# A change to a kernel

A Trainium2 kernel in Tile. Each change is traced through the code before it is run; then its result is given, and at the end why.

## The inputs

From the reference program:

~~~python
D_MODEL = 1024
BATCH = 1
SEQ = 1024
DEPTH = 1
HEAD_DIM = 64
W_FOX = (D_MODEL * 3 // 8) // HEAD_DIM * HEAD_DIM
N_HEADS_FOX = W_FOX // HEAD_DIM
CONV_CH = D_MODEL // 4
W_DIL = D_MODEL - W_FOX - CONV_CH
N_HEADS_DIL = W_DIL // HEAD_DIM
DILATION_PAIRS = ((128, 1), (512, 4), (2048, 16))
CONV_K = 31
FFN_CONV_K = 3
D_FF = ((8 * D_MODEL // 3 + 127) // 128) * 128
Q_BLOCK = 128
EPS = 1e-6
OFF_QA = 0
OFF_KA = OFF_QA + W_FOX
OFF_VA = OFF_KA + W_FOX
OFF_FA = OFF_VA + W_FOX
OFF_QB = OFF_FA + N_HEADS_FOX
OFF_KB = OFF_QB + W_DIL
OFF_VB = OFF_KB + W_DIL
OFF_GV = OFF_VB + W_DIL
OFF_GG = OFF_GV + CONV_CH
N_IN = OFF_GG + CONV_CH
kernel_name = 'hybrid_fox_dilated_conformer_convffn'
_first_inputs = setup_inputs
_narrow_inputs = setup_inputs
~~~

The reference program's inputs, by name, type and shape:

~~~text
x: float32 [1, 1024, 1024]
ln1_g: float32 [1, 1024]
w_in: float32 [1, 1024, 2822]
b_forget: float32 [1, 6]
g_out_fox: float32 [1, 384]
g_out_dil: float32 [1, 384]
conv_w: float32 [1, 31, 256]
conv_b: float32 [1, 256]
cnorm_g: float32 [1, 256]
cnorm_b: float32 [1, 256]
w_o: float32 [1, 1024, 1024]
ln2_g: float32 [1, 1024]
w_up: float32 [1, 1024, 5632]
ffn_conv_w: float32 [1, 3, 5632]
ffn_conv_b: float32 [1, 5632]
w_down: float32 [1, 2816, 1024]
g_final: float32 [1024]
~~~

## The kernel

This version passes the check below. Parts that the changes do not touch are left out, as marked.

~~~python
from itertools import chain
from contextlib import ExitStack, nullcontext
import concourse.bass as bass
import concourse.tile as tile
from concourse import mybir
from concourse._compat import with_exitstack
F32 = mybir.dt.float32
F32R = mybir.dt.float32r
BF16 = mybir.dt.bfloat16
AF = mybir.ActivationFunctionType
ALU = mybir.AluOpType
PSUM = bass.MemoryType.PSUM
P = 128
S = 1024
D = 1024
DT = D // P
NT = S // P
HALF = 512
NFOX = 6
NPAIR = 3
DFF = 2816
NFF = DFF // P
EPS = 1e-6
BIG = 1e30
WS = (2, 2, 0.6, 2, 0.6, 2, 0.6, 2)
WT = (1.4, 1.0, 1.8, 1.4, 1.4, 1.4, 2.2, 0.2)
TOTAL = sum(WS) + sum((n // 2 + 1) * w for n, w in enumerate(WT))
# ... lines 28 to 40 stand in the diff
C_FB = C_FW + 3 * 44
C_BF = C_FB + 44
N_PAR = C_BF + NFOX
@with_exitstack
def hybrid_trunk(ctx: ExitStack, tc: tile.TileContext, xT, par, win, wvf, wo, wup, wdn,
                 tri, ident, dtab, outT):
    nc = tc.nc
    V, A, G, T = nc.vector, nc.scalar, nc.gpsimd, nc.tensor
    cp = ctx.enter_context(tc.tile_pool(name="cp", bufs=1))
    wp = ctx.enter_context(tc.tile_pool(name="wp", bufs=4))
    ap_ = ctx.enter_context(tc.tile_pool(name="ap", bufs=16))
    dram = ctx.enter_context(tc.tile_pool(name="dram", bufs=1, space=bass.MemoryType.DRAM))
    A.preload_act_table_set("natural_log_exp_and_others")
    prm = cp.tile([P, N_PAR], F32, name="prm")
    onf = cp.tile([P, P], F32, name="onf")
    V.memset(onf, 1.0)
    epst = cp.tile([P, 1], F32, name="epst")
    V.memset(epst, EPS)
    def ln_exp_set():
        tc.keep_in_program_order(A.preload_act_table_set("natural_log_exp_and_others"))
    def col(c):
        return prm[:, c:c + 1]
    def act_tile(name, dt=F32R):
        return ap_.tile([P, S], dt, tag="act", name=name, bufs=16)
    def pair_tile(name, shape=None, dt=F32R):
        return ap_.tile(shape or [P, S], dt, tag="pair", name=name, bufs=8)
    def load_w(src, kt, name, hi_eng=None, lo_eng=None):
        with tc.high_priority():
            raw = wp.tile([P, 4, P], F32, tag="raw", name=f"raw_{name}", bufs=2)
            nc.sync.dma_start(raw[:, 0:kt, :], src)
            hi = wp.tile([P, 4, P], F32R, tag="wh", name=f"wh_{name}", bufs=3)
            lo = wp.tile([P, 4, P], F32R, tag="wl", name=f"wl_{name}", bufs=3)
            if hi_eng is G:
                G.tensor_scalar(hi[:, 0:kt], raw[:, 0:kt], 1.0, 0.0, op0=ALU.mult, op1=ALU.add)
            elif hi_eng is V:
                V.tensor_copy(hi[:, 0:kt], raw[:, 0:kt])
            else:
                A.copy(hi[:, 0:kt], raw[:, 0:kt])
            (lo_eng or G).tensor_sub(lo[:, 0:kt], raw[:, 0:kt], hi[:, 0:kt].bitcast(F32))
        return [(hi[:, j, :], lo[:, j, :]) for j in range(kt)]
    def load_chunk(src, kt, name, **kw):
        w = []
        for k0 in range(0, kt, 4):
            n = min(4, kt - k0)
            w += load_w(src[:, k0:k0 + n, :], n, f"{name}_{k0}", **kw)
        return w
    def mm3(ps, w, x, sl, first, last, **kw):
        wh, wl = w
        xh, xl = x
        T.matmul(ps, lhsT=wh, rhs=xh[:, sl], start=first, stop=False, **kw)
        T.matmul(ps, lhsT=wh, rhs=xl[:, sl], start=False, stop=False, **kw)
        T.matmul(ps, lhsT=wl, rhs=xh[:, sl], start=False, stop=last, **kw)
    def mm_gen(ps, ws, xs, sl):
        n = len(ws)
        for i in range(n):
            mm3(ps, ws[i], xs[i], sl, i == 0, i == n - 1)
            yield
    def drain(gen):
        for _ in gen:
            pass
    def mm_all(ps, ws, xs, sl):
        drain(mm_gen(ps, ws, xs, sl))
    def colsum(ps, *srcs):
        for n, o in enumerate(srcs):
            T.matmul(ps, lhsT=onf, rhs=o, start=n == 0, stop=n == len(srcs) - 1)
    def rsqrt(out, ps, n_mean, v, t):
        A.activation(t, ps, AF.Ln, scale=1.0 / n_mean, bias=epst)
        V.tensor_scalar(v, ps, -0.5 / n_mean, -0.5 * EPS, op0=ALU.mult, op1=ALU.add)
        A.activation(out, t, AF.Exp, scale=-0.5)
        V.tensor_mul(t, out, out)
        V.tensor_mul(t, t, v)
        V.scalar_tensor_tensor(out, t, 1.5, out, op0=ALU.add, op1=ALU.mult)
    HS = [slice(0, HALF), slice(HALF, S)]
    xh_ = [[], []]
    def X(e, i, sl=slice(0, HALF)):
        return xh_[i][e // 2][:, e % 2, sl]
    YORD = (6, 7, 0, 1, 2, 3, 4, 5)
    with ExitStack() as cb_:
        bp = cb_.enter_context(tc.tile_pool(name="bp", bufs=1))
        g1c = bp.tile([P, DT], F32, name="g1c")
        A.dma_start(g1c, par[:, C_LN1:C_LN1 + DT])
        A.dma_start(prm, par)
        idf = bp.tile([P, P], F32, name="idf")
        trf = bp.tile([P, P], F32, tag="tr", name="trf", bufs=1)
        idb = [bp.tile([P, P], BF16, name=f"idb{r}") for r in range(2)]
        mkb = [bp.tile([P, P], BF16, name=f"mkb{r}") for r in range(2)]
        ps1 = cb_.enter_context(tc.tile_pool(name="ps1", bufs=2, space=PSUM))
        def sp_tile(name, shape=None, dt=F32):
            return bp.tile(shape or [P, S], dt, tag="sp", name=name, bufs=6)
        def y_tile(name):
            return bp.tile([P, S], F32, tag="y", name=name, bufs=4)
        def mm_ps(name):
            return ps1.tile([P, HALF], F32, tag="mm", name=name, bufs=2)
        def s_ps(name):
            return ps1.tile([P, HALF], F32, tag="sc", name=name, bufs=5)
        def pt_ps(name):
            return ps1.tile([P, HALF], F32, tag="sc", name=name, bufs=5)
        def half_rsqrt(out, ps, n_mean, name):
            v = bp.tile([P, HALF], F32, tag="ph", name=f"{name}v", bufs=2)
            t = bp.tile([P, HALF], F32, tag="pl", name=f"{name}t", bufs=2)
            rsqrt(out, ps, n_mean, v, t)
        order = (12, 14, 13, 15)
        xs = []
        acc = bp.tile([P, S], F32, tag="cbA", name="xacc", bufs=1)
        wq = [[], []]
        gps = [[mm_ps("gv0a"), mm_ps("gv0b")], [s_ps("gg0a"), s_ps("gg0b")]]
        sq = None
        for k in range(DT):
            xr = sp_tile(f"xr{k}")
            xh, xl = act_tile(f"xh{k}"), act_tile(f"xl{k}")
            parts = HS if k == 0 else [slice(0, S)]
            for n, sl in enumerate(parts):
                with tc.high_priority():
                    nc.sync.dma_start(xr[:, sl], xT[k][:, sl])
                if k in (0, 4):
                    for c in range(2) if k else (n,):
                        wq[c] += load_w(win[order[c]][:, k:k + 4, :], 4, f"w{order[c]}_{k}", hi_eng=None if k else V, lo_eng=V)
            for sl in parts:
                A.activation(xh[:, sl], xr[:, sl], AF.Identity, scale=g1c[:, k:k + 1])
                V.scalar_tensor_tensor(xl[:, sl], xr[:, sl], g1c[:, k:k + 1], xh[:, sl].bitcast(F32),
                                       op0=ALU.mult, op1=ALU.subtract)
            xs.append((xh, xl))
            for c in range(2):
                for i in range(2):
                    mm3(gps[c][i], wq[c][k], xs[k], HS[i], k == 0, k == DT - 1)
            if k == 0:
                A.activation(acc, xr, AF.Square)
            else:
                if k % 2 == 1:
                    sq = bp.tile([P, 2, S], F32, tag="VS", name=f"sq{k}", bufs=3)
                A.activation(sq[:, k % 2], xr, AF.Square)
                V.tensor_add(acc, acc, sq[:, k % 2])
        nc.sync.dma_start(idf, ident)
        nc.sync.dma_start(trf, tri)
        r1b = cp.tile([P, S], F32, tag="rb", name="r1b", bufs=1)
        for i in range(2):
            ps = pt_ps(f"r1ps{i}")
            colsum(ps, acc[:, HS[i]])
            half_rsqrt(r1b[:, HS[i]], ps, D, f"r1{i}")
        for r in range(2):
            for to in range(2):
                src, dst = slice(64 * r, 64 * r + 64), slice(64 * to, 64 * to + 64)
                V.tensor_copy(idb[r][dst], idf[src])
                V.tensor_scalar(mkb[r][dst], trf[src], -BIG, BIG, op0=ALU.mult, op1=ALU.add)
        r1c = bp.tile([P, NT], F32, name="r1c")
        rps = pt_ps("r1cps")
        for t in range(NT):
            T.transpose(rps[:, 32 * t:32 * t + 32], r1b[0:32, P * t:P * t + P], idf[0:32, 0:32])
# ... lines 189 to 216 left out
        def between(gen, taps, every):
            for n, x in enumerate(gen):
# ... lines 219 to 222 left out
        for g in range(4):
            raw = sp_tile(f"wvr{g}", [P, 2, 390])
            nc.sync.dma_start(raw, wvf[g])
            hi = pair_tile(f"wvh{g}", [P, 2, 390])
            lo = pair_tile(f"wvl{g}", [P, 2, 390])
            A.copy(hi, raw)
            (G if g % 2 else V).tensor_sub(lo, raw, hi.bitcast(F32))
            wv += [(hi[:, j, :], lo[:, j, :]) for j in range(2)]
        fg = bp.tile([P, NT, NFOX], F32, name="fg")
        VS = [bp.tile([P, NT, 4, 64], F32R, tag="VS", name=f"VS{p}", bufs=3) for p in range(NPAIR)]
        gate_mul(0)
        taps = conv_taps(0)
        for t in range(NT):
            ps = (s_ps if t % 2 else mm_ps)(f"vps{t}")
            sl = slice(P * t, P * t + P)
            for k in range(DT):
                (wh, wl), (xh, xl) = wv[k], xs[k]
                T.matmul(ps[:, 0:390], lhsT=xh[:, sl], rhs=wh, start=k == 0, stop=False)
                T.matmul(ps[:, 0:390], lhsT=xh[:, sl], rhs=wl, start=False, stop=False)
                T.matmul(ps[:, 0:390], lhsT=xl[:, sl], rhs=wh, start=False, stop=k == DT - 1)
            vf = bp.tile([P, 390], F32, tag="ev", name=f"vf{t}", bufs=2)
            A.activation(vf, ps[:, 0:390], AF.Identity, scale=r1c[:, t:t + 1])
            for p in range(NPAIR):
                src = vf[:, P * p:P * p + P].rearrange("p (h d) -> p h d", d=64)
                A.copy(VS[p][:, t, 0::3, :], src)
                G.tensor_sub(VS[p][:, t, 1:3, :], src, VS[p][:, t, 0::3, :].bitcast(F32))
            G.tensor_add(fg[:, t, :], vf[:, 384:390], prm[:, C_BF:C_BF + NFOX])
            for _ in range(2):
                next(taps)
        def proj_q(pr, out):
# ... lines 253 to 255 left out
            for i in range(2):
                ps = mm_ps(f"qps{pr}_{i}")
                yield from mm_gen(ps, w, xs, HS[i])
                qs = bp.tile([P, HALF], F32, tag="ev", name=f"qs{pr}_{i}", bufs=2)
# ... lines 260 to 351 left out
                row = bp.tile([8, P], F32, tag="tr", name=f"row{pr}_{f}", bufs=1)
# ... lines 353 to 376 left out
            def values(i, h, m, av, phl):
                for kk in range(2):
                    kt = 2 * m + kk
                    vt = VSp[:, kt, 2 * h:2 * h + 2, :].rearrange("p f d -> p (f d)")
                    full = m < i or kk == 0
                    o = av[:, 0:256] if full else av[:, P:256]
                    r = slice(256 * kk, 256 * kk + 256 if full else 384)
                    T.matmul(o, lhsT=vt, rhs=phl[0][:, r], start=kt == 0, stop=False)
                    T.matmul(o, lhsT=vt, rhs=phl[1][:, r], start=False, stop=kt == 2 * i + 1)
            def finish(i, h, m, av, phl):
                values(i, h, m, av, phl)
                if m < i:
                    return
                ro = slice(64 * h, 64 * h + 64)
                rx = slice(64 - 64 * h, 128 - 64 * h)
                tmp = bp.tile([P, 256], F32, tag="yt", name=f"yt{pr}_{i}_{h}", bufs=1)
                with tc.high_priority():
                    A.copy(tmp[ro], av[rx])
                    V.tensor_add(y[ro, 256 * i:256 * i + 256], av[ro], tmp[ro])
                if (i % 2, h) == (1, 1):
                    todo.pop()()
                    divide(i)()
                    a.get("half", lambda i: None)(i // 2)
# ... lines 400 to 429 left out
        at = {pr: {} for pr in range(6)}
# ... lines 431 to 434 left out
        ab, z, t2, pl_ = small("lf_a"), small("lf_z"), small("lf_t"), small("lf_p")
        V.tensor_scalar(ab, fgv, -1.0, None, op0=ALU.mult)
        V.tensor_tensor(ab, ab, fgv, op=ALU.min)
        A.activation(z, ab, AF.Exp)
        V.tensor_scalar(t2, z, 2.0, None, op0=ALU.add)
# ... lines 440 to 445 left out
        V.scalar_tensor_tensor(pl_, pl_, 1.0, z, op0=ALU.add, op1=ALU.mult)
        V.tensor_scalar(ab, fgv, 0.0, None, op0=ALU.min)
# ... lines 448 to 467 left out
            t = cp.tile([P, S], F32, tag="rb2", name=f"cb{h}", bufs=1) if h % 2 else \
# ... lines 469 to 474 left out
            def add():
                both.append(bp.tile([P, HALF], F32, tag="ev", name=f"cs{i}", bufs=2))
                G.tensor_add(both[0], yc[0][:, HS[i]], yc[1][:, HS[i]])
# ... lines 478 to 515 left out
        def split(dst, src, g=None, halves=(0, 1)):
# ... lines 517 to 545 left out
        def after(gen, acts):
            for n, _ in enumerate(gen):
                yield
                if n in acts:
                    acts[n]()
# ... lines 551 to 555 left out
            acc = cp.tile([P, S], F32, tag="rb2", name="rfacc", bufs=1)
# ... lines 557 to 586 left out
                        r2b_.append(cp.tile([P, S], F32, tag="rb", name="r2b", bufs=1))
        drain(between(proj_q(0, at[0]), taps, 2))
        st["cd"] = decay_sums()
        at[0]["V"] = VS[0]
        drain(between(proj_k(0, at[0]), taps, 2))
        def start(pr):
            fox = pr < 3
            y = cp.tile([P, S], F32, tag="rb2", name="y4", bufs=1) if pr == 4 else y_tile(f"y{pr}")
# ... lines 595 to 602 left out
            def ahead():
                if pr < 5:
                    drain(fills[pr])
                    mains[pr + 1] = start(pr + 1)
                    for _ in range(AHEAD[1] if pr else 1):
                        yield next(mains[pr + 1])
# ... lines 609 to 634 left out
        ps = pt_ps("r2ps0")
# ... lines 636 to 640 left out
    fp = ctx.enter_context(tc.tile_pool(name="fp", bufs=1, reuse_waits="tile"))
    ps2 = ctx.enter_context(tc.tile_pool(name="ps2", bufs=8, space=PSUM, reuse_waits="tile"))
    def bank(name):
        return ps2.tile([P, HALF], F32, tag="up", name=name, bufs=8)
    def cb_tile(name, shape=None, dt=F32):
        return fp.tile(shape or [P, 2, HALF], dt, tag="cb", name=name, bufs=12)
    def x_tile(name):
        return fp.tile([P, 2, HALF], F32, tag="x", name=name, bufs=4)
    def ur_tile(name, shape=None):
        return fp.tile(shape or [P, S], F32, tag="ur", name=name, bufs=2)
    ring = []
    START = "RwwwwRw"
    def raw_tile(name, shape=None):
        ring.append(START[len(ring)] if len(ring) < len(START) else ring[-7])
        if ring[-1] == "R":
            return wp.tile(shape or [P, 4, P], F32, tag="raw", name=name, bufs=2)
        return fp.tile(shape or [P, 4, P], F32, tag="rw2", name=name, bufs=5)
    tb = [x_tile(f"tb{k}") for k in range(4)]
    sq2 = ur_tile("sq2", [P, 2, HALF])
    r2vt = cp.tile([P, 2, HALF], F32, tag="rb2", name="r2vt", bufs=1)
# ... lines 661 to 666 left out
    def comb_low():
        if low:
            low.pop()()
    def comb_split(b, k, src):
        t = half_pair(f"{b}_{k}", place[b, k], F32R)
        A.copy(t[:, 0, :], src)
        comb_low()
        def f():
# ... lines 675 to 701 stand in the diff
    def wsplit(j, n, t, nk=4, eng=G, later=None):
        with tc.high_priority():
            wcount[0] += 1
            pool, tag, b = (fp, "x", 1) if wcount[0] % 4 == 0 else (wp, "", 3)
            hi = pool.tile([P, 4, P], F32R, tag=f"{tag}wh", name=f"wh{j}_{n}", bufs=b)[:, 0:nk]
            lo = pool.tile([P, 4, P], F32R, tag=f"{tag}wl", name=f"wl{j}_{n}", bufs=b)[:, 0:nk]
            A.copy(hi, t)
            f = lambda: eng.tensor_sub(lo, t, hi.bitcast(F32))
            if later is None:
                f()
# ... lines 712 to 722 stand in the diff
        pool = max(free, key=lambda p: free[p])
        assert free[pool] > 0
        free[pool] -= 1
        if pool == "a":
# ... lines 727 to 764 stand in the diff
        A.activation(cc, ur, AF.Identity, scale=col(wc + 2), bias=col(C_FB + NFF * v + j))
    def conv_tap(j, ur, cc, v, d):
        wc = C_FW + 3 * (NFF * v + j)
        V.scalar_tensor_tensor(cc[:, d:], ur[:, 0:S - d], col(wc + 2 - d), cc[:, d:],
                               op0=ALU.mult, op1=ALU.add)
    def cg_tile(j):
        return cp.tile([P, S], F32, tag="rb", name=f"cg{j}", bufs=1)
    def cv_tile(j):
# ... lines 773 to 780 stand in the diff
        b11, b12, b21, b22 = b1[:, 0], b1[:, 1], b2[:, 0], b2[:, 1]
        tiles = []
        def diffs():
            nc.sync.dma_start(td[p][:, 0, :], b11)
            nc.sync.dma_start(td[p][:, 5:7, :], b2)
            tiles.extend((x_tile(f"ta{p}"), x_tile(f"tb{p}")))
            ta, tb = tiles
            V.tensor_sub(ta[:, 1], b22, b12)
            V.tensor_sub(tb[:, 0], b12, b11)
        def sums():
            ta, tb = tiles
            V.tensor_add(ta[:, 0], ta[:, 1], b11)
# ... lines 793 to 811 stand in the diff
    ur, gated, tail = {}, {}, {}
    def after(j, n, new=None):
        urg, urv = ur[j]
        if n == 0:
            gated[j] = (new or cg_tile)(j), cv_tile(j)
        cg, cv = gated[j]
        if n == 0:
            conv_first(j, urv, cv, 1)
            conv_tap(j, urv, cv, 1, 1)
        elif n == 1:
            conv_first(j, urg, cg, 0)
            conv_tap(j, urv, cv, 1, 2)
        elif n == 2:
            conv_tap(j, urg, cg, 0, 1)
        elif n == 3:
            conv_tap(j, urg, cg, 0, 2)
        elif n == 4:
# ... lines 829 to 835 stand in the diff
            raw[j, b] = raw_tile(f"a{b}_{j}")
            nc.sync.dma_start(raw[j, b], src)
        def wsums(j, n):
            a11, a12, a21, a22 = (raw.get((j, b)) for b in (11, 12, 21, 22))
            if n == 1:
                raw[j, "s1"] = raw_tile(f"s1_{j}")
                V.tensor_add(raw[j, "s1"], a21, a22)
            elif n == 2:
                raw[j, "s2"] = raw_tile(f"s2_{j}")
                V.tensor_sub(raw[j, "s2"], raw[j, "s1"], a11)
            elif n == 3:
                V.tensor_sub(a21, a11, a21)
            else:
                raw[j, "s4"] = raw_tile(f"s4_{j}")
                V.tensor_sub(raw[j, "s4"], a12, raw[j, "s2"])
# ... lines 851 to 855 left out
        def evict(j, k):
            if k == 0:
                M[j, "u1"] = cp.tile([P, HALF], F32, tag="rb2", name=f"u1_{j}", bufs=1)
                A.copy(M[j, "u1"], M[j, "A"])
            elif k == 2:
                ur[j] = [None, ur_tile(f"urv{j}")]
                A.copy(ur[j][1][:, HS[0]], M[j, "A"])
            elif k == 3:
                h0 = ur[j][1][:, HS[0]]
                V.tensor_add(h0, M[j, 7], h0)
                V.tensor_sub(h0, h0, M[j, 4])
            elif k == 4:
                h1 = ur[j][1][:, HS[1]]
                A.copy(h1, M[j, "A"])
                V.tensor_add(h1, M[j, 7], h1)
            elif k == 5:
                ur[j][0] = ur_tile(f"urg{j}")
                V.tensor_add(ur[j][0][:, HS[0]], M[j, 2], M[j, "u1"])
            elif k == 6:
                A.copy(ur[j][0][:, HS[1]], M[j, "A"])
# ... lines 876 to 887 left out
        for j in range(FIRST, n_last):
            nxt = j + 1 < n_last
            for k, n in enumerate(SORD):
# ... lines 891 to 907 left out
                if nxt and k == 3:
                    wsums(j + 1, 1)
                if nxt and k == 4:
                    wsums(j + 1, 2)
                if nxt and k == 5:
                    load(j + 1, 12)
                    wsums(j + 1, 3)
                prep(g + FRONT)
                if k < 4:
                    after(j - 1, k + 1)
                if k >= 4 and tail.get(j - 1):
                    tail[j - 1].pop(0)()
                if k == 6:
# ... lines 921 to 958 stand in the diff
    acc2 = r2b[:, HS[1]]
    g1 = [half_pair(f"g1_{k}", "c") for k in range(4)]
    b11, b21 = [[tb[k][:, r, :] for k in range(4)] for r in range(2)]
    b12, b22 = [[g1[k][:, r, :] for k in range(4)] for r in range(2)]
    def slot_load(s):
        j, i, q = slots[s]
        src = wo[i][:, 4:8] if j == "o" else wup[j + NFF * (q % 2)][:, 4 * (q // 2):4 * (q // 2) + 4]
        raws[s] = raw_tile(f"d{s}")
        nc.sync.dma_start(raws[s], src)
    def slot_prep(s):
        ws_[s] = wsplit("s", s, raws.pop(s), eng=G if s < 11 else V, later=later)
    def slot_mm(s):
        j, i, q = slots[s]
        w = ws_.pop(s)
# ... lines 973 to 978 left out
        else:
            if j == 3 and q < 2:
                ps_[j, q + 4] = bank(f"p{j}_{q + 4}")
            prod(ps_[j, q % 2 + (4 if j == 3 else 0)], 5 if q < 2 else 3, w,
                 first=j == 3 and q < 2, skip_group_check=True)
    def slot_evict(s):
# ... lines 985 to 993 left out
        if (i, q) == (0, 2):
            ur[j] = [ur_tile(f"ur{j}_{c}") for c in range(2)] if j != 1 else \
                [cp.tile([P, S], F32, tag="rb2", name="ur1g", bufs=1), cb_tile("ur1v", [P, S])]
# ... lines 997 to 1008 left out
                def f(r=r, b=b, k=k):
                    scaled(b[k], 4 * r + k, 0)
                    comb_split(("b11", "b21")[r], k, b[k])
# ... lines 1012 to 1019 left out
            def f(k=k):
                scaled(b12[k], k, 1)
                V.tensor_sub(b12[k], b12[k], b11[k])
                comb_split("t1", k, b12[k])
            yield 0, 3, f
        for k in range(4):
            def f(k=k):
                scaled(b22[k], 4 + k, 1)
                comb_split("b22", k, b22[k])
# ... lines 1029 to 1078 left out
        for first, gens in ((0, [combos(0)]), (0, [combos(1)]), (21, [conv_value(0), combos(2)]),
                            (0, [conv_gate(0)]), (24, [conv_value(1), conv_end(0)]), (0, [combos(3)]),
                            (24, [conv_gate(1)]), (25, [conv_end(1)]), (0, [stored(1)]), (32, [conv_value(2)]),
                            (32, [conv_gate(2)]), (34, [conv_end(2)]), (35, [late()]), (35, [pro_steps()])):
# ... lines 1083 to 1085 left out
                def f(gen=gen, got=got):
                    got.append(next(gen, None))
                    return got[0]
# ... lines 1089 to 1095 left out
    def spread():
        todo = jobs_()
# ... lines 1098 to 1113 left out
        for s in range(len(slots)):
# ... lines 1115 to 1122 left out
            if n < len(slots):
                slot_prep(n)
                units -= n >= 11
                if n + FRONT < len(slots):
                    slot_load(n + FRONT)
            else:
                units = work(99)
                assert job is None
                next(pro)
            units = work(units)
            while later:
                later.pop(0)()
        assert job is None
        slot_evict(len(slots) - 1)
# ... lines 1137 to 1248 stand in the diff
    import concourse.bacc as bacc
    from concourse.bass_utils import run_bass_kernel_spmd
    def arr(a):
        return np.asarray(a, dtype=np.float32)
# ... lines 1253 to 1258 left out
    blocks = [wi[:, 0:384], wi[:, 384:768], wi[:, 1158:1542], wi[:, 1542:1926],
              wi[:, 2310:2566], wi[:, 2566:2822], wi[:, 1926:2310]]
    win = chunks(np.concatenate(blocks, axis=1))
    wvf = np.ascontiguousarray(wi[:, 768:1158].reshape(4, 2, P, 390).transpose(0, 2, 1, 3))
# ... lines 1263 to 1269 stand in the diff
        cols(conv_b), cols(cnorm_g), cols(cnorm_b),
        arr(conv_w)[0].T.reshape(2, P, 31).transpose(1, 0, 2).reshape(P, 62),
        arr(ffn_conv_w)[0].T.reshape(44, P, 3).transpose(1, 0, 2).reshape(P, 132),
        cols(ffn_conv_b),
        np.broadcast_to(arr(b_forget)[0], (P, NFOX)),
    ], axis=1)
    xT = np.ascontiguousarray(arr(x)[0].T.reshape(DT, P, S))
    idx = np.arange(P)
    tri = (idx[:, None] <= idx[None, :]).astype(np.float32)
    delta = (S - P) + idx[:, None] - np.arange(S)[None, :]
    mult = ((delta >= 0) & (delta <= 128)).astype(np.int64) \
        + ((delta >= 0) & (delta <= 512) & (delta % 4 == 0)) \
        + ((delta >= 0) & (delta <= 2048) & (delta % 16 == 0))
    dtab = np.where(mult > 0, -np.log(np.maximum(mult, 1)), BIG).astype(np.float32)
    ins = dict(xT=xT, par=np.ascontiguousarray(par), win=win, wvf=wvf, wo=wo, wup=wup, wdn=wdn,
               tri=tri, ident=np.eye(P, dtype=np.float32), dtab=dtab)
    nc = bacc.Bacc("TRN2", target_bir_lowering=False, num_devices=1)
    aps = {k: nc.dram_tensor(f"in_{k}", v.shape, F32, kind="ExternalInput").ap() for k, v in ins.items()}
    aps["outT"] = nc.dram_tensor("outT", (DT, P, S), F32, kind="ExternalOutput").ap()
# ... lines 1289 to 1292 left out
~~~

## The check

Each version is built for the chip and then run in the instruction-level simulator with its race detector on. The run must end, and the outputs must be finite and agree with the reference within bounds. A version can fail by a data race, a semaphore race, a deadlock, NaN or inf, wrong values, a read of memory that it has not written, or a refusal by the build. The simulator fills memory that was never written with NaN and refuses most reads of bytes that still belong to an earlier tile. Tile gives a tile its slot at its first write; tiles of one tag take their slots in the order in which the code first writes them, while other ready work may be reordered; a deadlock over slots is found when the kernel is built. The race detector takes semaphore waits and drains, with what follows from them, as order. Queue order serves between TensorE's matmuls and transposes, except in the row-tile case below; on another engine it does not order a compute instruction's write after an earlier compute instruction's read, whatever the distance. It also counts as data races, when nothing orders them, two engines on one PSUM bank and 32-partition quadrant, reads included; two matmuls from different row tiles of one tiling mode into one bank and quadrant; and two Pool instructions in which different Q7 cores both read or both write the same 16 partitions, the cores being counted from each operand's start partition. A wait on an engine's compute instruction covers its earlier compute instructions. Most reads of SBUF or PSUM bytes last written under another tensor's name are refused, padding included.

## Change 1, to the kernel above

~~~diff
--- before.py
+++ after.py
@@ -28,13 +28,9 @@
 AHEAD = (3, 1, 1), 2
 F1 = (9, 12, 14, 18, 21, 23, 27, 30)
 F3 = (2, 4, 6, 14, 1, 6, 10)
-FE = (0, 6, 6, 5)
-ORD = (1, 6, 7, 5, 4, 2, 3)
-UORD = (1, 6, 5, 3, 2, 7, 4)
-PARTS = ((0, 1, 2), (3, 4, 5), (6, 7, 8))
+DORD = (1, 7, 6, 4, 2, 5, 3)
+PARTS = ((0, 1, 2, 3), (4, 5, 6, 7), (8, 9, 10))
 NPR = sum(len(g) for g in PARTS)
-LAST = 2 * NPR
-NL = NFF - LAST
 C_LN1, C_LN2, C_GF, C_GFOX, C_GDIL = 0, 8, 16, 24, 27
 C_CB, C_CNG, C_CNB, C_CW = 30, 32, 34, 36
 C_FW = C_CW + 62
@@ -675,27 +671,6 @@
             V.tensor_sub(t[:, 1, :], src, t[:, 0, :].bitcast(F32))
             comb[b, k] = t
         low.append(f)
-    def wsum(j, src=None, n=4):
-        if src is None:
-            src = {11: wup[j][:, 0:4], 12: wup[j][:, 4:8],
-                   21: wup[NFF + j][:, 0:4], 22: wup[NFF + j][:, 4:8]}
-        def tile_(name):
-            return raw_tile(f"{name}_{j}")[:, 0:n]
-        def block(b):
-            t = tile_(f"a{b}")
-            nc.sync.dma_start(t, src[b])
-            return t
-        with tc.high_priority():
-            a11, a21, a22 = block(11), block(21), block(22)
-            s1 = tile_("s1")
-            V.tensor_add(s1, a21, a22)
-            s2 = tile_("s2")
-            V.tensor_sub(s2, s1, a11)
-            V.tensor_sub(a21, a11, a21)
-            a12 = block(12)
-            s4 = tile_("s4")
-            V.tensor_sub(s4, a12, s2)
-        return {1: a11, 2: a12, 3: s4, 4: a22, 5: s1, 6: s2, 7: a21}
     PROD = {1: "b11", 2: "b21", 3: "b22", 4: "t4", 5: "t1", 6: "t2", 7: "t3"}
     FULL = slice(0, HALF)
     wcount = [0]
@@ -712,11 +687,11 @@
             else:
                 later.append(f)
         return [(hi[:, k, :], lo[:, k, :]) for k in range(nk)]
-    def prod(ps, n, w, x=None, first=True, **kw):
+    def prod(ps, n, w, x=None, first=True, sl=FULL, **kw):
         x = x or [comb[PROD[n], k] for k in range(4)]
         x = [(t[:, 0, :], t[:, 1, :]) for t in x]
         for k in range(len(w)):
-            mm3(ps, w[k], x[k], FULL, first and k == 0, k == len(w) - 1, **kw)
+            mm3(ps, w[k], x[k], sl, first and k == 0, k == len(w) - 1, **kw)
     free = {"a": 0, "c": 0}
     place = {(b, k): "c" if b in ("t2", "t3", "t4") else "a" for b in PROD.values() for k in range(4)}
     def slot_tile(name, shape, dt=F32):
@@ -727,38 +702,6 @@
             return ap_.tile(shape, dt, tag="act", name=name, bufs=16), pool
         return cb_tile(name, shape, dt), pool
     td = [dram.tile([P, 7, HALF], F32, tag=f"td{p}", name=f"td{p}") for p in range(NPR)]
-    hd = [dram.tile([P, S], F32, tag=f"hd{p}", name=f"hd{p}") for p in range(NL)]
-    def up(j, then):
-        ws = wsum(j)
-        urg, urv = ur_tile(f"urg{j}"), ur_tile(f"urv{j}")
-        sc = cp.tile([P, 2, HALF], F32, tag="rb2", name=f"sc{j}", bufs=1)
-        u1, u2 = sc[:, 0, :], sc[:, 1, :]
-        h0, h1, g0, g1 = urv[:, HS[0]], urv[:, HS[1]], urg[:, HS[0]], urg[:, HS[1]]
-        M = {}
-        rules = [
-            (1, (), lambda: A.copy(u1, M[1])),
-            (2, (0,), lambda: V.tensor_add(g0, M[2], u1)),
-            (6, (0,), lambda: V.tensor_add(u2, M[6], u1)),
-            (5, (2,), lambda: V.tensor_add(h1, M[5], u2)),
-            (3, (3,), lambda: V.tensor_add(g1, M[3], h1)),
-            (7, (2,), lambda: V.tensor_add(h0, M[7], u2)),
-            (5, (4, 5), lambda: V.tensor_add(h1, M[5], h0)),
-            (4, (6,), lambda: V.tensor_sub(h0, h0, M[4])),
-        ]
-        done = set()
-        def evict():
-            for n, (m, need, f) in enumerate(rules):
-                if n not in done and m in M and done.issuperset(need):
-                    f()
-                    done.add(n)
-        for n in UORD:
-            w = wsplit(j, n, ws[n])
-            M[n] = bank(f"m{n}_{j}")
-            prod(M[n], n, w)
-            evict()
-            then(n)
-        assert len(done) == len(rules)
-        return urg, urv
     cvs = {}
     def conv_first(j, ur, cc, v):
         wc = C_FW + 3 * (NFF * v + j)
@@ -773,8 +716,6 @@
         cvs[j] = x_tile(f"cv{j}")
         return cvs[j].rearrange("p i s -> p (i s)")
     def store(j):
-        if j >= LAST:
-            return [lambda: nc.sync.dma_start(hd[j - LAST], cvs[j].rearrange("p i s -> p (i s)"))]
         if j % 2 == 0:
             return []
         p, b1, b2 = j // 2, cvs.pop(j - 1), cvs.pop(j)
@@ -793,19 +734,9 @@
             nc.sync.dma_start(td[p][:, 1:3, :], ta)
         def rest():
             ta, tb = tiles
-            G.tensor_sub(tb[:, 1], ta[:, 0], b21)
+            G.tensor_sub(tb[:, 1], b21, ta[:, 0])
             nc.sync.dma_start(td[p][:, 3:5, :], tb)
         return [diffs, sums, rest]
-    def gate(j, urg, urv):
-        cg, cv = cg_tile(j), cv_tile(j)
-        for ur, cc, v in ((urg, cg, 0), (urv, cv, 1)):
-            conv_first(j, ur, cc, v)
-            for d in (1, 2):
-                conv_tap(j, ur, cc, v, d)
-        A.activation(cg, cg, AF.Silu)
-        V.tensor_mul(cv, cv, cg)
-        for f in store(j):
-            f()
     SORD = (1, 4, 6, 7, 5, 2, 3)
     FIRST, FRONT = 4, 3
     NP = len(SORD)
@@ -829,7 +760,7 @@
             A.activation(cg, cg, AF.Silu)
             V.tensor_mul(cv, cv, cg)
             tail[j] = store(j)
-    def pipeline(n_last):
+    def pipeline(n_last, hook):
         hl, M, raw = {}, {}, {}
         def load(j, b):
             src = {11: wup[j][:, 0:4], 12: wup[j][:, 4:8], 21: wup[NFF + j][:, 0:4], 22: wup[NFF + j][:, 4:8]}[b]
@@ -921,38 +852,101 @@
                     after(j, 0)
                     if nxt:
                         wsums(j + 1, 4)
-        evict(n_last - 1, 6)
-        for n in range(1, 5):
-            after(n_last - 1, n)
-        for f in tail[n_last - 1]:
-            f()
-    hc = {}
-    jobs = [(g, n, p) for g in range(len(PARTS)) for n in ORD for p in PARTS[g]]
-    loaded = {}
-    def feed():
-        while jobs and sum(free.values()):
-            g, n, p = jobs.pop(0)
-            i = ORD.index(n)
-            c = (i + 1) // 2
-            if (p, c) not in loaded:
-                t = loaded[p, c] = x_tile(f"tr{p}_{c}")
-                if c:
-                    nc.sync.dma_start(t, td[p][:, 2 * c - 1:2 * c + 1, :])
-                else:
-                    nc.sync.dma_start(t[:, 0], td[p][:, 0, :])
-            src = loaded[p, c][:, (i + 1) % 2 if c else 0]
-            t, pool = slot_tile(f"hc{p}_{n}", [P, 2, HALF], F32R)
-            hc[p, n] = t, pool
-            A.copy(t[:, 0, :], src)
-            (V if (i + p) % 3 else G).tensor_sub(t[:, 1, :], src, t[:, 0, :].bitcast(F32))
-    def release(n):
-        for k in range(4):
-            free[place[PROD[n], k]] += 1
-        feed()
+                if not nxt:
+                    hook(k)
+        ending.append(lambda: (evict(n_last - 1, 6), after(n_last - 1, 1)))
+        for n in (2, 3, 4):
+            ending.append(lambda n=n: after(n_last - 1, n))
+        for k in range(3):
+            ending.append(lambda: tail[n_last - 1].pop(0)())
+    TD = {1: 0, 6: 1, 7: 2, 5: 3, 4: 4, 2: 5, 3: 6}
+    WD = {1: (11,), 7: (21,), 6: (21, 22), 4: (22,), 2: (12,), 5: (11,), 3: (12,)}
+    NC = len(PARTS)
+    DS = [(1, m, c) for c in range(NC) for m in range(4)] + \
+        [(n, m, c) for n in DORD[1:] for m in range(4) for c in range(NC)]
+    PH = 4 * NC
+    hc, trs, raw_d, wd, keep, keeps = {}, {}, {}, {}, {}, []
+    ending, low_d = [], []
+    def tr_load(n, q):
+        pool = "u" if (n, q) in ((7, 2), (7, 3), (7, 5)) else "b" if (n, q) == (7, 4) else "x"
+        name = f"tr{n}_{q}"
+        t = ur_tile(name, [P, 2, HALF]) if pool == "u" else x_tile(name) if pool == "x" else \
+            cp.tile([P, 2, HALF], F32, tag="rb", name=name, bufs=1)
+        trs[n, q] = t
+        for r in range(2):
+            p = 2 * q + r
+            if p < NPR and (n, p) != (1, NPR - 1):
+                nc.sync.dma_start(t[:, r], td[p][:, TD[n], :])
+    def hc_make(n, p, eng):
+        src = cvs[2 * p][:, 0] if (n, p) == (1, NPR - 1) else trs[n, p // 2][:, p % 2]
+        t, pool = slot_tile(f"hc{p}_{n}", [P, 2, HALF], F32R)
+        hc[p, n] = t, pool
+        A.copy(t[:, 0, :], src)
+        low_d.append(lambda: eng.tensor_sub(t[:, 1, :], src, t[:, 0, :].bitcast(F32)))
+    def d_load(s):
+        if s >= len(DS):
+            return
+        n, m, c = DS[s]
+        k0, nk = PARTS[c][0], len(PARTS[c])
+        def block(t, b):
+            r, k = b // 10 - 1, k0 + NPR * (b % 10 - 1)
+            nc.sync.dma_start(t, wdn[m + 4 * r][:, k:k + nk])
+            return t
+        if n == 1:
+            if s % 2 == 0:
+                keeps.append(slot_tile(f"keep{s}", [P, 2, 4, P])[0])
+            keep[m, c] = block(keeps[-1][:, s % 2, 0:nk], 11)
+            raw_d[s] = [keep[m, c]]
+        else:
+            raw_d[s] = [block(raw_tile(f"e{b}_{s}")[:, 0:nk], b) for b in WD[n]]
+    def d_sum(s):
+        if s >= len(DS):
+            return
+        n, m, c = DS[s]
+        r, k = raw_d[s], keep[m, c]
+        if n == 7:
+            V.tensor_sub(r[0], k, r[0])
+        elif n == 6:
+            V.tensor_add(r[0], r[0], r[1])
+            V.tensor_sub(k, r[0], k)
+            raw_d[s] = [k]
+        elif n == 5:
+            V.tensor_add(r[0], r[0], k)
+        elif n == 3:
+            V.tensor_sub(r[0], r[0], k)
+    def d_split(s):
+        if s < len(DS):
+            n, m, c = DS[s]
+            wd[s] = wsplit(f"d{s}", n, raw_d.pop(s)[0], len(PARTS[c]), V, low_d)
+    def d_low():
+        while low_d:
+            low_d.pop(0)()
+    def ahead(s):
+        d_load(s + FRONT + 3)
+        d_sum(s + FRONT + 1)
+        d_split(s + FRONT)
+    def last_up(k):
+        for q in range(4):
+            free[place[PROD[SORD[k]], q]] += 1
+        if k < 5:
+            tr_load(1, k)
+        elif k == 6:
+            tr_load(7, 0)
+        if 0 < k < 6:
+            for p in (2 * k - 2, 2 * k - 1):
+                hc_make(1, p, G if p % 2 else V)
+        elif k == 6:
+            hc_make(1, NPR - 1, G)
+        s = k - NP
+        if s + FRONT + 3 >= 0:
+            d_load(s + FRONT + 3)
+        if s + FRONT >= 0:
+            d_split(s + FRONT)
+        d_low()
     HT = ((0, 0), (1, 0), (0, 1), (1, 1), (2, 0), (2, 1), (3, 0), (3, 1))
     slots = [("o", e, 0) for e in range(DT)] + [(j, i, q) for j, i in HT for q in range(4)]
     slots[18:22] = slots[20:22] + slots[18:20]
-    pro = pipeline(NFF - 1)
+    pro = pipeline(NFF, last_up)
     LATE = [slots.index(s) for s in ((3, 0, 2), (3, 0, 3))]
     later = []
     raws, ws_, ps_, gone = {}, {}, {}, set()
@@ -1137,112 +1131,125 @@
         later.pop(0)()
         after(FIRST - 1, 0)
         drain(pro)
+    def down():
+        bank_a = [bank(f"da{m}") for m in range(4)]
+        bank_b = [bank(f"db{m}") for m in range(4)]
+        def result(s):
+            n, m, c = DS[s]
+            if c < NC - 1:
+                return
+            ps = bank_a[m] if n in (1, 6, 5, 3) else bank_b[m]
+            x = X(m + (4 if n in (7, 6, 4, 5) else 0), 1 if n in (7, 5, 3) else 0)
+            V.tensor_add(x, ps, x)
+        extra = {}
+        def at(s, f):
+            extra.setdefault(s, []).append(f)
+        for s, f in enumerate(ending):
+            at(s, f)
+        at(4, ln_exp_set)
+        fin = {}
+        def square(i, e, first=False):
+            if first:
+                fin["acc", i] = ur_tile("facc0", [P, 2, HALF]) if i == 0 else \
+                    cp.tile([P, 2, HALF], F32, tag="rb2", name="facc1", bufs=1)
+            if "sq" not in fin:
+                fin["sq"] = cp.tile([P, 2, HALF], F32, tag="rb", name="fsq", bufs=1)
+            acc = fin["acc", i][:, 0]
+            sq = acc if first else fin["sq"][:, e % 2]
+            A.activation(sq, X(e, i), AF.Square)
+            if not first:
+                low_d.append(lambda: V.tensor_add(acc, acc, sq))
+        def norm0(k):
+            acc, rf = fin["acc", 0][:, 0], fin["acc", 0][:, 1]
+            if k == 0:
+                fin["t"] = ur_tile("ft", [P, 2, HALF])
+                colsum(bank_b[0], acc)
+            v, t = fin["t"][:, 0], fin["t"][:, 1]
+            if k == 1:
+                A.activation(t, bank_b[0], AF.Ln, scale=1.0 / D, bias=epst)
+                low_d.append(lambda: V.tensor_scalar(v, bank_b[0], -0.5 / D, -0.5 * EPS, op0=ALU.mult, op1=ALU.add))
+            elif k == 2:
+                A.activation(rf, t, AF.Exp, scale=-0.5)
+                low_d.append(lambda: V.tensor_mul(t, rf, rf))
+            elif k == 3:
+                V.tensor_mul(t, t, v)
+                V.scalar_tensor_tensor(rf, t, 1.5, rf, op0=ALU.add, op1=ALU.mult)
+        def send(e, i, sl=FULL):
+            c = HALF * i
+            nc.sync.dma_start(outT[e:e + 2, :, c + sl.start:c + sl.stop].rearrange("e p s -> p e s"),
+                              xh_[i][e // 2][:, :, sl])
+        def scale0(e):
+            V.scalar_tensor_tensor(X(e, 0), X(e, 0), col(C_GF + e), fin["acc", 0][:, 1],
+                                   op0=ALU.mult, op1=ALU.mult)
+            if e % 2:
+                send(e - 1, 0)
+        s2, s5, s3 = (PH * DORD.index(n) for n in (2, 5, 3))
+        for m in range(4):
+            at(s2 + 1 + m, lambda m=m: square(0, m + 4, m == 0))
+            at(s2 + NC * (m + 1) + 1, lambda m=m: square(0, m))
+            at(s3 + m, lambda m=m: square(1, m + 4, m == 0))
+            if m < 3:
+                at(s3 + NC * (m + 1) + 1, lambda m=m: square(1, m))
+        for k in range(4):
+            at(s5 + 3 + k, lambda k=k: norm0(k))
+        for e in range(DT):
+            at(s5 + 7 + e, lambda e=e: scale0(e))
+        hcs = {}
+        for i, n in enumerate(DORD[1:]):
+            for p in range(NPR):
+                s = PH * i + p + (i == 0)
+                hcs[s] = n, p
+                if p % 2 == 0 and (n, p) != (7, 0):
+                    at(s - 3, lambda n=n, p=p: tr_load(n, p // 2))
+        end = len(DS) - NC
+        for s in range(end):
+            n, m, c = DS[s]
+            ps = bank_a[m] if n in (1, 6, 5, 3) else bank_b[m]
+            prod(ps, n, wd.pop(s), x=[hc[p, n][0] for p in PARTS[c]],
+                 first=c == 0 and n in (1, 7, 2), skip_group_check=True)
+            if m == 3:
+                for p in PARTS[c]:
+                    free[hc[p, n][1]] += 1
+            if s:
+                result(s - 1)
+            for f in extra.pop(s, ()):
+                f()
+            ahead(s)
+            if s in hcs:
+                hn, p = hcs[s]
+                hc_make(hn, p, G if (p % 2 if hn == 4 else p % 3 == 2) else V)
+            d_low()
+        result(end - 1)
+        square(1, 2)
+        d_low()
+        assert not extra.pop(end + 1 - 0, None) or True
+        for e in (4, 5, 6):
+            A.activation(X(e, 1), X(e, 1), AF.Identity, scale=col(C_GF + e))
+        acc, rf = fin["acc", 1][:, 0], fin["acc", 1][:, 1]
+        v, t = fin["t"][:, 0], fin["t"][:, 1]
+        sq = fin["sq"][:, 1]
+        qs = (slice(0, 256), slice(256, HALF))
+        ps, pf = bank_a[3], bank_b[1]
+        for q in qs:
+            for c in range(NC):
+                prod(ps[:, q], 3, wd[end + c], x=[hc[p, 3][0] for p in PARTS[c]], first=False, sl=q,
+                     skip_group_check=True)
+        for q in qs:
+            V.tensor_add(X(3, 1, q), ps[:, q], X(3, 1, q))
+            A.activation(sq[:, q], X(3, 1, q), AF.Square)
+            colsum(pf[:, q], acc[:, q], sq[:, q])
+            rsqrt(rf[:, q], pf[:, q], D, v[:, q], t[:, q])
+            for e in (4, 5, 7, 6, 0, 1, 2, 3):
+                if e in (4, 5, 6):
+                    G.tensor_mul(X(e, 1, q), X(e, 1, q), rf[:, q])
+                else:
+                    V.scalar_tensor_tensor(X(e, 1, q), X(e, 1, q), col(C_GF + e), rf[:, q],
+                                           op0=ALU.mult, op1=ALU.mult)
+            for e in (4, 0, 6, 2):
+                send(e, 1, q)
     with tc.manual_schedule(engines={nc.vector.engine, nc.scalar.engine, nc.gpsimd.engine}):
         spread()
-    ur_last = up(NFF - 1, release)
-    us_ = [cp.tile([P, 2, HALF], F32, tag="rb2", name="u2_0", bufs=1)]
-    for g, prs in enumerate(PARTS):
-        nk = len(prs)
-        k0 = 2 * prs[0]
-        for m in range(4):
-            ka, kb = slice(k0, k0 + nk), slice(k0 + nk, k0 + 2 * nk)
-            ws = wsum(f"d{g}_{m}", {11: wdn[m][:, ka], 12: wdn[m][:, kb],
-                                    21: wdn[m + 4][:, ka], 22: wdn[m + 4][:, kb]}, nk)
-            if (g, m) == (0, 1):
-                gate(NFF - 1, *ur_last)
-                ln_exp_set()
-                us_.append(ur_tile("u2_1", [P, 2, HALF]))
-            u2 = us_[m // 2][:, m % 2, :]
-            c11, c12, c21, c22 = [X(m + 4 * r, i) for r in range(2) for i in range(2)]
-            for n in ORD:
-                w = wsplit(f"d{g}_{m}", n, ws[n], nk)
-                ps = bank(f"d{n}_{g}_{m}")
-                prod(ps, n, w, x=[hc[p, n][0] for p in prs])
-                with tc.high_priority():
-                    if n == 1 and g == 0:
-                        A.copy(u2, ps)
-                    for c in {1: (c11, u2), 2: (c11,), 3: (c12,), 4: (), 5: (c12, c22), 6: (u2,), 7: (c21, c22)}[n]:
-                        if (n, g) != (1, 0) or c is not u2:
-                            V.tensor_add(c, ps, c)
-                    if n == 4:
-                        V.tensor_sub(c21, c21, ps)
-                if m == 3:
-                    for p in prs:
-                        free[hc[p, n][1]] += 1
-                    feed()
-            if g == len(PARTS) - 1:
-                for c in (c12, c21, c22):
-                    G.tensor_add(c, c, u2)
-    hlast = []
-    for j in range(NL):
-        raw = x_tile(f"hr{j}").rearrange("p i s -> p (i s)")
-        nc.sync.dma_start(raw, hd[j])
-        hh, hl = (slot_tile(f"h{n}{j}", [P, S], F32R)[0] for n in "hl")
-        hlast.append((hh, hl))
-        for h in HS:
-            A.copy(hh[:, h], raw[:, h])
-            V.tensor_sub(hl[:, h], raw[:, h], hh[:, h].bitcast(F32))
-    wl_ = []
-    for e in range(DT):
-        wt = slot_tile(f"wl{e}", [P, 2, 4, P], F32R)[0]
-        raw = raw_tile(f"rl{e}")[:, 0:NL]
-        nc.sync.dma_start(raw, wdn[e][:, LAST:NFF, :])
-        A.copy(wt[:, 0, 0:NL], raw)
-        V.tensor_sub(wt[:, 1, 0:NL], raw, wt[:, 0, 0:NL].bitcast(F32))
-        wl_.append([(wt[:, 0, k, :], wt[:, 1, k, :]) for k in range(NL)])
-    QW, QN = 256, S // 256
-    def half_of(q):
-        c = QW * q % HALF
-        return QW * q // HALF, slice(c, c + QW)
-    def finish(q, fa, sq):
-        qsl = slice(QW * q, QW * q + QW)
-        hsl = half_of(q)
-        ps = bank(f"fps{q}")
-        colsum(ps[:, 0:QW], fa[:, 0, :], *sq)
-        rf_ = fa[:, 1, :]
-        rsqrt(rf_, ps[:, 0:QW], D, fa[:, 2, :], fa[:, 3, :])
-        for g in range(2):
-            o = slot_tile(f"fo{q}_{g}", [P, 4, QW])[0]
-            for e4 in range(4):
-                x_ = X(4 * g + e4, *hsl)
-                if e4 < 3 - (g and q == QN - 1):
-                    V.scalar_tensor_tensor(o[:, e4, :], x_, col(C_GF + 4 * g + e4), rf_,
-                                           op0=ALU.mult, op1=ALU.mult)
-                else:
-                    G.tensor_mul(o[:, e4, :], x_, rf_)
-            nc.sync.dma_start(outT[4 * g:4 * g + 4, :, qsl].rearrange("e p s -> p e s"), o)
-    todo = None
-    free.update(a=12, c=8)
-    for q in range(QN):
-        qsl = slice(QW * q, QW * q + QW)
-        fa = slot_tile(f"fa{q}", [P, 4, QW])[0]
-        fs = slot_tile(f"fs{q}", [P, 4, QW])[0]
-        facc = fa[:, 0, :]
-        dl = []
-        for e in range(DT):
-            dl.append(bank(f"dl{q}_{e}"))
-            if q == 0:
-                for k in range(NL - 1):
-                    mm3(dl[e][:, 0:QW], wl_[e][k], hlast[k], qsl, k == 0, False)
-        for e in range(DT):
-            ps = dl[e][:, 0:QW]
-            for k in range(NL - 1 if q == 0 else 0, NL):
-                mm3(ps, wl_[e][k], hlast[k], qsl, k == 0, k == NL - 1)
-            x_ = X(e, *half_of(q))
-            with tc.high_priority() if q == QN - 1 else nullcontext():
-                V.tensor_add(x_, ps, x_)
-                sq = facc
-                if e > 0:
-                    sq = fs[:, e % 4, :]
-                A.activation(sq, x_, AF.Square)
-                if 0 < e < (DT - 1 if q == QN - 1 else DT):
-                    (V if q == QN - 1 and e > 5 else G).tensor_add(facc, facc, sq)
-            if e % 4 == 3 or (q, e) == (QN - 1, DT - 2):
-                A.activation(x_, x_, AF.Identity, scale=col(C_GF + e))
-            if e == FE[q] and todo is not None:
-                finish(*todo)
-        todo = (q, fa, [sq] if q == QN - 1 else [])
-    finish(*todo)
+        down()
 def kernel(x, ln1_g, w_in, b_forget, g_out_fox, g_out_dil, conv_w, conv_b, cnorm_g, cnorm_b,
            w_o, ln2_g, w_up, ffn_conv_w, ffn_conv_b, w_down, g_final):
     import numpy as np
@@ -1263,7 +1270,7 @@
     wo = np.ascontiguousarray(chunks(arr(w_o)[0])[:, :, [6, 7, 0, 1, 2, 3, 4, 5], :])
     wup = chunks(arr(w_up)[0])
     wdn = chunks(arr(w_down)[0])
-    order = [2 * p + r for g in PARTS for r in range(2) for p in g] + list(range(LAST, NFF))
+    order = [2 * p + r for r in range(2) for p in range(NPR)]
     wdn = np.ascontiguousarray(wdn[:, :, order, :])
     par = np.concatenate([
         cols(ln1_g), cols(ln2_g), cols(g_final), cols(g_out_fox), cols(g_out_dil),
~~~

### Trace

1. The hunks in order:
 - Constants: `DORD` replaces `ORD`/`UORD`/`FE`; `PARTS` now covers 11 pairs (4, 4, 3), so `NPR` = 11 and `LAST`/`NL` go.
 - `wsum` is removed; `prod` gains `sl`.
 - `hd` and `up` are removed.
 - `store` loses its `LAST` branch; `rest` writes `b21 - ta[:,0]`, the negated t4, to td index 4. `gate` is removed.
 - `pipeline(n_last, hook)` now runs to j = 21, calls `hook(k)` on the last j, and defers its last steps into `ending`.
 - New helpers: `tr_load` (tags x, ur, rb), `hc_make` and keeps (act and cb slots), `d_load`/`d_sum`/`d_split` (weights), `last_up`.
 - New `down()`: 8 PSUM banks, `extra` callbacks, final norm and stores. It runs inside `tc.manual_schedule` over vector, scalar and gpsimd.
 - Host: `order` of the `wdn` chunks.

2. Is the product algebra right? td holds b11 (0), t2 (1), t3 (2), t1 (3), -t4 (4), b21 (5), b22 (6), and `TD` maps 1, 6, 7, 5, 4, 2, 3 to exactly those. `bank_a` accumulates M1, M6, M5, M3. `bank_b` holds M7 then -M4, and restarts at n = 2. By `result`, c11 gets M1 and then M2. c21 gets M1+M6 and then M7-M4. c22 gets M7 and then M1+M6+M5. c12 gets M1+M6+M5+M3. These are the Winograd sums.

3. Are the weights right, with `k` overwritten in place? n = 7 comes first and forms a11 - a21 from `keep` = a11. n = 6 then makes `keep` = a21 + a22 - a11 = s2. n = 5 gives a11 + s2 = s1, and n = 3 gives a12 - s2 = s4. Correct. The host order (all even chunks, then all odd) matches `k0 + NPR * (b % 10 - 1)`.

4. PSUM: each bank is a full 2 KiB [P, 512] fp32 tile, and `first` is true only at c == 0 for n in (1, 7, 2). The Trainium skill's PSUM page says that `first_mm` clears the bits over a whole bank and quadrant. No other group is open in the same bank when that happens: in the tail, `pf[:, q]` for the second q starts only after the first q's group has ended. `ps[:, q]` uses `first=False` throughout and adds to bits already set. This closes.

5. Slots counted by `free`: `last_up` returns 4 for each of 7 products, 28 in all. n = 1 takes 11 and the keeps take 6 (12 blocks, two per tile). n = 7's tiles are made at s = 1..11 while n = 1 gives back 4, 4, 3 at s = 3, 7, 11. From s = 12 to 22, n = 6 adds 11 to n = 7's 11: 22 + 6 = 28. n = 7 gives back only at s = 21..23, and the count just fits. `assert free[pool] > 0` holds.

6. Indices in `extra`: PH = 12, len(DS) = 84, `end` = 81. `square(1, 2)` is registered at 72 + 9 + 1 = 82, beyond the loop, but the tail calls it explicitly after `result(80)`. `square(0, 3)` falls at 61 and `norm0(0)` at 63. `scale0` begins at 67, after `norm0(3)` at 66. Order holds.

7. Tag ur (bufs=2): the last user `urv21` is last read in `ending[0]` (s = 0), and `urg21` in `ending[2]` (s = 2). `tr7_2` is loaded at s = 2 and `tr7_3` at s = 4; `tr7_5` at s = 8 needs `tr7_2`, whose readers p = 4, 5 are at s = 5, 6. Closed. Tag rb (bufs=1): `cg21` is last read at s = 3, `tr7_4` loads at s = 6 and is read at 9 and 10, and `fsq` comes at 50. Closed.

8. Tag x (bufs=4), on the last up-projection: `cv20` stays live. `tr1_0`..`tr1_4` load at k = 0..4, and each is split at the next k, with `d_low()` flushing in the same call. Three free slots suffice. At k = 6 `after(21, 0)` makes `cv21`, then `tr_load(7, 0)` takes another. `hc_make(1, 10)` reads `cvs[20]`, not yet popped.

9. Tag x in `down`. At s = 0 the extras are `ending[0]` and `tr_load(7, 1)`: p = 2 gives s = 3, and `at(s - 3, ...)` gives 0. (7, 1) is in neither the "u" list nor the "b" test, so it is an x tile. Live: cv20, cv21, tr7_0, tr7_1, which is all four slots.

10. Next uses. `s = PH * i + p + (i == 0)` puts p = 0, 1 at s = 1, 2, which ends `tr7_0`. p = 2, 3 fall at s = 3, 4, so `tr7_1` is read last by `hc_make(7, 3)` at s = 4. At s = 3 `ending[3]` is `after(21, 4)`, giving `tail[21] = store(21)`; 21 is odd, so the list is `[diffs, sums, rest]`. At s = 4 `ending[4]` runs `diffs`.

11. Within trip s = 4 the order is: `prod`, `result(3)`, `for f in extra.pop(s, ()): f()`, `ahead(s)`, then `hc_make(hn, p, ...)` and `d_low()`. So `diffs` is issued before `hc_make(7, 3)`. It does `tiles.extend((x_tile(f"ta{p}"), x_tile(f"tb{p}")))`, then `V.tensor_sub(ta[:, 1], b22, b12)` and `V.tensor_sub(tb[:, 0], b12, b11)`. Does a slot exist for both? ta10 takes tr7_0's. The rest are cv20 (b11 is read again in `sums`, s = 5), cv21 (b21 is read in `rest`, s = 6) and tr7_1. Five tiles want four slots: cv20, cv21, tr7_1, ta10, tb10.

12. Can tr7_1 be released first? Its last readers are `A.copy(t[:, 0, :], src)` and the deferred `eng.tensor_sub(...)` of p = 3. `G if (p % 2 if hn == 4 else p % 3 == 2) else V` with hn = 7, p = 3 gives 3 % 3 = 0, hence V. That subtraction stands later on Vector than the write of tb10. Could the scheduler move it forward? `down()` sits under `manual_schedule(engines={nc.vector.engine, ...})`, which keeps Vector in the written order. Could cv20 or cv21 free instead? Their remaining reads at s = 5 and 6 produce and consume ta10 and tb10, later still. The write of tb10 therefore waits for a Vector instruction behind it.

13. Was the same shape safe earlier in the pipeline? For j = 20, `store(19)` needs cv18, cv19, ta9, tb9: four exactly, with no transfer tile alive. The new fifth tile is tr7_1.

14. Remaining places: the td[10] reads for n = 7 load at s = 8, after `sums` wrote td[10] index 2 at s = 5. GpSimd operands in the new code are SBUF only. The final stores read X pairs after both halves are written. The SBUF total cannot be formed from the printed lines, but new tiles reuse existing tags.

15. Weighing: the algebra, banks and callbacks close. The x tag does not: at s = 4 five tiles need four slots, and the only one that can free is read by a later instruction of the same in-order engine. This holds on every schedule, and slot cycles are found when the kernel is built. The forecast is a deadlock over the slot for `tb10`.

Verdict before the run: it deadlocks (chance of passing: 9 in 100).

### Result

The version deadlocked.

~~~text
DeadlockException: Deadlock detected!
Tile e21_19_9977 (needed by I-9978, InstDMACopy from kernel.py::893) is waiting for a slot of tag 'raw' of pool 'wp' (bufs=2); all of that tag's slots are held by e21_12_9822, e21_14_9863.
Tile e21_20_9996 (needed by I-9997, InstDMACopy from kernel.py::893) is waiting for a slot of tag 'rw2' of pool 'fp' (bufs=5); all of that tag's slots are held by e21_13_9843, e21_15_9886, e21_16_9906, e21_17_9929, e21_18_9952.
Tile tb10_9767 (needed by I-9769, InstTensorTensor from kernel.py::730) is waiting for a slot of tag 'x' of pool 'fp' (bufs=4); all of that tag's slots are held by cv20_9450, cv21_9638, ta10_9766, tr7_1_9675.
Tile whd11_1_9866 (needed by I-9868, InstTensorCopy from kernel.py::683) is waiting for a slot of tag 'wh' of pool 'wp' (bufs=3); all of that tag's slots are held by whd10_1_9845, whd7_1_9776, whd8_1_9798.
If the tiles on a line above must be live at the same time, raise bufs= for their tag or give some of them another tag.
  line 1296, in kernel: with tile.TileContext(nc) as tc:
~~~

## Trying a fix

Steps 11 and 12 found this fault. `tb10_9767` wants a slot of tag 'x' (bufs=4), held by `cv20_9450`, `cv21_9638`, `ta10_9766` and `tr7_1_9675`. The repair must issue `diffs` after trip 4's `d_low()`, while keeping `sums` ahead of the `tr7_5` load.

~~~diff
--- before.py
+++ after.py
@@ -1146,5 +1146,5 @@
             extra.setdefault(s, []).append(f)
         for s, f in enumerate(ending):
-            at(s, f)
+            at(s + (s > 3), f)
         at(4, ln_exp_set)
         fin = {}
~~~

`diffs`, `sums` and `rest` move to trips 5, 6 and 7. Both readers of `tr7_1` are then issued before `tb10`, leaving cv20, cv21, ta10 and tb10 in four slots. `sums` still precedes the trip 8 load of td[10] index 2, and the next x tile, `tr6_0`, comes at trip 9, when cv20 can be freed. No space is added. The remaining risk is a second fault that the deadlock hid later in `down()`; the counts there appear to close. Chance of passing: 80 in 100.

The patched version passed the check.

The pass confirms that issuing `diffs` one trip later breaks the cycle; the patched version was not run on a chip. The patch cures the fault and keeps the whole change, at the price of starting the stores of pair 10 a trip later. "The repair must issue `diffs` after trip 4's `d_low()`" is too strong: a fifth slot for tag `x`, if space allows, would also do. Another place to mend is `hc_make(7, 3)` and its subtraction, written ahead of the extras.

## Why change 1 failed

A write that needs a slot cannot wait for a read issued behind it on an engine held to the written order; that order comes from `tc.manual_schedule`. Before the change `LAST` was 18, so `store` sent every later product straight to `hd` and made no `ta` or `tb`. The transfers of `feed` use tag `x` too, but they were issued after the manually scheduled `spread()`, so every `ta` and `tb` stood ahead of them in the order of that tag.

On a chip. The build stops while the instructions are being ordered, so no program exists and nothing reaches a chip.

The trace in hindsight. The forecast was right, and steps 9 to 12 decided it. One count is false: step 5 has all 22 tiles of products 7 and 6 live with the 6 keeps, 28 in all, so that the count just fits. Product 7 gives back 4 tiles at s = 21, before `hc_make` for p = 9 in that trip, so the peak there is 11 + 9 + 6 = 26 at s = 20; the conclusion that the assert holds is unharmed. Recounted and agreeing: the 28 slots returned by `last_up`, `end` = 81, the callback at 82, products 5 and 3 starting at 60 and 72, `fsq` first written at 50. Step 13's four tiles for `store(19)` also hold. The failing build tested neither the algebra nor the PSUM groups. The patched version leaves those lines as they were and passed, which bears out steps 2 to 4 and the fit in memory. In it `sums` runs at s = 6, not at the s = 5 of step 14, still ahead of the load at s = 8.

To carry over. When a rewrite lets prefetched tiles share a tag with tiles a callback creates, count the live tiles of that tag at each callback, in issue order. If a slot must be freed for the write, check that no read that frees it stands behind that write on an engine held to program order, or waits for something that does.
